# A change to a kernel

A Trainium2 kernel in raw Bass. Each change is traced through the code before it is run; then its result is given, and at the end why.

## The inputs

From the reference program:

~~~python
D_MODEL = 1024
BATCH = 1
SEQ = 512
DEPTH = 2
GRID_W = 64
CTX_LEN = 256
EXPAND = 2
D_INNER = EXPAND * D_MODEL
HG_HEAD_DIM = 128
HG_HEADS = D_INNER // HG_HEAD_DIM
HG_STREAMS = 5
FT_GROUPS = 8
FT_GROUP_DIM = D_INNER // FT_GROUPS
CHUNK = 64
N_MIXERS = 2
N_HGRN = (DEPTH + 1) // 2
N_FOURIER = DEPTH // 2
EPS = 1e-6
DEPTH_2 = 1
N_META = 16
D_RNN = 1024
N_RNN_HEADS = 4
RNN_HEAD_DIM = D_RNN // N_RNN_HEADS
RNN_CONV_WIDTH = 4
RG_LRU_C = 8.0
D_CONV = 1024
CONV_WIDTH = 31
D_FF = 2816
FFN_RESIDUAL_WEIGHT = 0.5
IN_SIZES = (D_RNN, D_RNN, D_CONV, D_CONV, D_MODEL, D_MODEL)
IN_TOTAL = sum(IN_SIZES)
IN_SPLITS = tuple(int(v) for v in np.cumsum(IN_SIZES)[:-1])
_drawn_inputs = setup_inputs
def setup_inputs(seed=0):
    out = dict(first_inputs(seed))
    for name, value in second_inputs(seed + 1).items():
        if name != "x":
            out[name + "_2"] = value
    return out
def setup_inputs(seed=0):
    import zlib
    import numpy as np
    out = dict(_drawn_inputs(seed))
    spreads = {}
    factors = {'ctx': 7.924,
     'c_ctx': 8.0,
     'ada_b': 4.779,
     'norm_g': 3.14,
     'hg_lb_logits': 6.511,
     'hg_norm_g': 4.358,
     'ffn1_norm_2': 6.461,
     'mix_norm_2': 6.388,
     'b_in_2': 9.824,
     'rnn_conv_b_2': 12.127,
     'rg_b_a_2': 61.123,
     'rg_b_x_2': 49.451,
     'conv_dw_b_2': 64.0,
     'conv_ln_g_2': 61.368,
     'conv_ln_b_2': 200.0,
     'conv_b_proj_2': 200.0,
     'ffn2_norm_2': 21.987,
     'final_norm_2': 21.067}
    for name, (base, spread) in spreads.items():
        noise = np.random.default_rng([zlib.crc32(name.encode()), seed]).standard_normal(out[name].shape)
        drawn = base * np.exp(spread * noise) if base else spread * noise
        out[name] = __import__('jax').numpy.asarray(drawn.astype(out[name].dtype))
    for name, factor in factors.items():
        out[name] = (out[name] * factor).astype(out[name].dtype)
    return out
~~~

## The kernel

This version passes the check below. Parts that the changes do not touch are left out, as marked.

~~~python
from contextlib import ExitStack
import numpy as np
import concourse.bass as bass
from concourse import mybir
F32 = mybir.dt.float32
F32R = mybir.dt.float32r
I32 = mybir.dt.int32
ALU = mybir.AluOpType
ACT = mybir.ActivationFunctionType
ds = bass.ds
P = 128
D = 1024
KD = D // P
E = 2048
HEADS = E // P
T = 512
TT = T // P
TC = 256
# ... lines 19 to 21 left out
GROUPS = 8
META = 16
TM = META + T
HALF = TM // 2
# ... lines 26 to 31 left out
EPS = 1e-6
# ... lines 33 to 40 left out
VEC = {}
_at = 0
for _n, _s in _sizes:
    VEC[_n] = _at
    _at += _s
NVEC = _at
PER = {"head": 25 + 2 * (KD - 1), "mix": 74}
WIDE = (0, 1, 2, 3, 4, 5, 7, 8, 10, 11, 12, 13)
RG_A, RG_X = 6, 9
ORDER = ((0, 1, 2, 3, 4), (1, 0, 5, 4, 3))
class Own:
    def __init__(self, eng, sem):
        self.eng, self.sem, self.base, self.i, self.per, self.n = eng, sem, 0, 0, 0, 0
    def mark(self, instruction):
        instruction.then_inc(self.sem, 1)
        self.n += 1
    def wait(self, lag=0):
        self.eng.wait_ge(self.sem, self.i * self.per + self.base + self.n - lag)
    def link(self, instruction):
        self.mark(instruction)
        self.wait()
    def enter(self, i, per):
        self.base += self.n
        self.n, self.i, self.per = 0, i, per
    def leave(self, trips):
        assert self.n == self.per, f"{self.sem.name}: {self.n} signals an iteration, not {self.per}"
        self.base += trips * self.per
        self.n, self.i, self.per = 0, 0, 0
class Region:
    def __init__(self, nc, start):
        self.nc, self.at, self.start = nc, start, start
    def take(self, name, shape, dt=F32):
        size = int(np.prod(shape[1:])) * 4
        tensor = self.nc.alloc_sbuf_tensor_at(name, shape, dt, offset=self.at)
        self.at += (size + 31) // 32 * 32
        return tensor
    def over(self):
        return Region(self.nc, self.at)
# ... lines 79 to 87 left out
    (wide, _), (step, m) = a.ap
    return bass.AP(a.tensor, a.offset, [[wide, P], [b.offset - a.offset, 2], [step, m], [0, n]])
def halves(ap):
    return ap.rearrange("p (a b) -> p a b", a=2)
def program(nc, wts, ada_in, gate_in, x_in, ctx_in, meta_in, vec_in, mask_in, ident_in, dft_in, chan_in, out):
    nblocks = wts.shape[0]
    with ExitStack() as top:
        def sem(name):
            return top.enter_context(nc.semaphore(name))
# ... lines 97 to 100 left out
        vec = g.take("vec", [P, NVEC])
        ones_d = g.take("ones_d", [P, P])
        ones_h = g.take("ones_h", [P, P])
        ident = g.take("ident", [P, P])
# ... lines 105 to 110 stand in the diff
        gates = g.take("gates", [P, 16, 2])
        scale = g.take("scale", [P, 3, KD])
        csil = g.take("csil", [P, KD, 2])
        lbt = g.take("lbt", [P, 6, 2 * HEADS])
        rgc = g.take("rgc", [P, 8, KD])
        r = g.over()
# ... lines 117 to 146 left out
        ada_raw = (r_tail.take("ada_raw0", [P, 4, BLK]), h_tail.take("ada_raw1", [P, 12, BLK]))
        ada_row = r_tail.take("ada_row", [2, 4, T])
# ... lines 149 to 159 stand in the diff
        u_hi, u_lo = f.take("u_hi", [P, 2, T], F32R), f.take("u_lo", [P, 2, T], F32R)
        p_hi, p_lo = f.take("p_hi", [P, 2, T], F32R), f.take("p_lo", [P, 2, T], F32R)
        o_sb, yf, yg = f.take("o_sb", [P, 256]), f.take("yf", [P, T]), f.take("yg", [P, T])
# ... lines 163 to 174 stand in the diff
        mk = m.over()
        cv = mk.take("cv", [P, KD, T])
# ... lines 177 to 183 left out
        pp, odd_taps = mk.take("pp", [P, 2, TM]), n2["tmp"][:, 1, 0:T]
        m = m.over()
        mg_hi, mg_lo = m.take("mg_hi", [P, KD, T], F32R), m.take("mg_lo", [P, KD, T], F32R)
        mt, centred_sq = m.take("mt", [P, 2, T]), m.take("centred_sq", [P, KD, T])
        m = b.over()
        fin = m.take("fin", [P, KD, T])
        ps = top.enter_context(nc.psum_tensor("ps", [P, 8, T], F32))
        w_loaded = [sem(f"w_loaded{s}") for s in range(2)]
# ... lines 192 to 198 stand in the diff
        ident_in_s = sem("ident_loaded")
        ADA_LOADS = [(ada_raw[0][:], 0, 4), (ada_raw[1][:, 0:4], 4, 8), (ada_raw[1][:, 4:8], 8, 12),
                     (ada_raw[1][:, 8:12], 12, 16)]
        ada_part = sem("ada_part")
        ada_loaded = [sem(f"ada_loaded{n}") for n in range(len(ADA_LOADS))]
        gate_loaded, gate_used = sem("gate_loaded"), sem("gate_used")
        consts_set = sem("consts_set")
        small = {e: sem(f"small_{e}") for e in ("act", "dve")}
        own_s = {e: sem(f"own_{e}") for e in ("act", "dve")}
        ada_done, ada_copied = sem("ada_done"), sem("ada_copied")
# ... lines 209 to 211 left out
        gates_ready = sem("gates_ready")
        k_grown, k_woven = sem("k_grown"), sem("k_woven")
        y_ready, y_hi_ready = sem("y_ready"), sem("y_hi_ready")
        y_cut = sem("y_cut")
        z_taken = sem("z_taken")
        def residual_sems(tag):
            return {k: sem(f"{tag}_{k}") for k in ("res", "sq", "add")}
        def norm_sems(tag):
# ... lines 220 to 232 stand in the diff
        ln_pe, ln_act, ln_dve = sem("ln_pe"), sem("ln_act"), sem("ln_dve")
        ln_norm, ln_silu, ln_hi, ln_lo = [sem(f"ln_{n}") for n in ("norm", "silu", "hi", "lo")]
        conv_done = sem("conv_done")
        YA = {"res": sem("projection_read")}
        mg_sum, mg_hi_s, mg_lo_s = sem("mg_sum"), sem("mg_hi_done"), sem("mg_lo_done")
        def col(name, j, n=1):
            return vec[:, ds(VEC[name] + j, n)]
        def row(t, j):
            return t[:, j] if isinstance(j, int) else t[:, ds(j, 1)].rearrange("p a n -> p (a n)")
# ... lines 242 to 246 left out
            def enter(self, i, per):
                self.i, self.per = i, per
            def leave(self, trips):
                self.base += trips * self.per
                self.i = self.per = 0
            def slot(self, k):
                return k % 2, self.i * (self.per // 2) + (self.base // 2 + k // 2)
            def wait_done(self, eng, k):
                s, use = self.slot(k)
                eng.wait_ge(w_used[s], use + 2)
        block = top.enter_context(nc.Block())
        @block.sync
        def _(sp):
# ... lines 260 to 269 left out
        def _(pool):
# ... lines 271 to 273 left out
            with pool.Fori(0, HEADS) as i:
                pool.wait_ge(gate_used, i + 1)
                pool.dma_start(gate_raw[:], gate_in[ds(i, 1)].rearrange("a p n -> p (a n)")
                               ).then_inc(gate_loaded, 16)
            pool.wait_ge(w_used[1], 3 * HEADS + 1)
            pool.dma_start(x1[:], x_in).then_inc(x1_in_s, 16)
# ... lines 280 to 298 stand in the diff
                        last = nc.tensor.matmul(o, w, xp, start=start and n == 0,
                                                stop=stop and n == 2)
                return last
            def take(k):
                s, use = st.slot(k)
                pe.wait_ge(lo_ready[s], use + 2)
                return s
            def tiles(s, outs, xs, ks, start, stop, first=0):
                for n, k in enumerate(ks):
                    c = slice((first + n) * P, (first + n + 1) * P)
                    last = three(outs, w_hi[:, s, c], w_lo[:, s, c], *xs(k),
                                 start=start and n == 0, stop=stop and n == len(ks) - 1)
                return last
            def whole(hi, lo, a=0, b=T):
                return lambda k: ([hi[:, k, a:b]], [lo[:, k, a:b]])
            def halved(hi, lo):
                return lambda k: ([hi[:, k, 0:HALF], hi[:, k, HALF:TM]],
# ... lines 316 to 323 stand in the diff
                                                start=True, stop=True)
                else:
                    last = nc.tensor.matmul(ps[:, 6, 0:n], ones_d[:], src[:, 0:n], start=True, stop=True)
                last.then_inc(N["mean"], 1)
            def tile_cols(t):
                return slice(t * P, (t + 1) * P)
            pe.sem_inc(w_used[0], 1)
            pe.sem_inc(w_used[1], 1)
            pe.sem_inc(gate_used, 1)
# ... lines 333 to 352 left out
            def as_cut(N, xs, earlier=0):
                def of(k):
                    pe.wait_ge(N["lo"], k + 1 + earlier)
                    return xs(k)
                return of
            def pe_head(i, j):
                def free(k):
                    pe.wait_ge(acc_free, i * 6 + (k + 1))
                def begin_output(k, part):
                    xs = whole(y_hi, y_lo)
# ... lines 363 to 368 left out
                def project(k, part):
# ... lines 370 to 374 left out
                    if part == "a":
                        s = take(k)
                        free(k)
                        xs = whole(h_hi, h_lo)
                        tiles(s, [ps[:, a]], as_cut(N0, xs) if j is None and k == 0 else xs, range(4), True, False)
                    elif part == "b":
                        xs = whole(h_hi, h_lo)
# ... lines 382 to 385 left out
                    elif part == "c":
                        xs = whole(hc_hi, hc_lo, 0, TC)
# ... lines 388 to 481 left out
            def residual(R, trips, nb, xs, n, nk=KD, done=0):
                with pe.Fori(0, trips) as i:
                    st.enter(i, 2 * nb)
                    for a in range(2):
                        o = bank2(2 * a) if n == TM else [ps[:, 2 * a]]
                        for q in range(nb):
                            s = take(a * nb + q)
                            if q == 0:
                                pe.wait_ge(R["res"], i * 2 + (done + a + 1))
                            tiles(s, o, xs, range(q * KD, q * KD + nk), q == 0, q == nb - 1
                                  ).then_inc(w_used[s], 1)
                st.leave(trips)
# ... lines 494 to 496 left out
                tiles(s, [ps[:, k]], as_cut({"lo": y_cut}, whole(y_hi, y_lo)), range(8, 16), False, True
                      ).then_inc(w_used[s], 1)
# ... lines 499 to 501 left out
            def pe_group(i, j):
                def project(k):
# ... lines 504 to 507 left out
                    xs = whole(g_hi, g_lo)
# ... lines 509 to 544 left out
            with pe.Fori(0, GROUPS - 1) as j:
                st.enter(j, 4)
                pe_group(j + 1, j)
            st.leave(GROUPS - 1)
# ... lines 549 to 583 stand in the diff
                for k in range(14):
                    s = take(k)
                    if k in WIDE:
                        p_ = WIDE.index(k)
                        pe.wait_ge(mx_acc, i * 14 + 3 + (WIDE[p_ - 2] if p_ > 1 else WIDE[p_ - 2] - 14))
                        xs = halved(n_hi, n_lo) if k < 6 else whole(n_hi, n_lo, META, TM)
                        o = bank2(2 * (p_ % 2)) if k < 6 else [ps[:, 2 * (p_ % 2)]]
                        tiles(s, o, xs if k else as_cut(NMIX, xs), range(KD), True, True).then_inc(w_used[s], 1)
# ... lines 592 to 603 left out
            for k in range(KD):
                if k == KD - 1:
                    pe.wait_ge(conv_done, 1)
                last = nc.tensor.matmul(ps[:, 6], ones_d[:], cv[:, k], start=k == 0, stop=k == KD - 1)
            last.then_inc(ln_pe, 1)
            residual(YA, 1, 1, whole(a_hi, a_lo), T, done=4)
            for k in range(KD):
                pe.wait_ge(ln_act, k + 1)
                last = nc.tensor.matmul(ps[:, 7], ones_d[:], centred_sq[:, k], start=k == 0, stop=k == KD - 1)
            last.then_inc(ln_pe, 1)
            residual(YA, 1, 1, whole(a_hi, a_lo), T, done=6)
# ... lines 615 to 634 stand in the diff
                act.wait_ge(w_used[s], use + 1)
                run(w_hi[:, s], w_raw[:, s], ACT.Copy).then_inc(hi_ready[s], 1)
            def after(k):
                st.wait_done(act, k)
# ... lines 639 to 647 stand in the diff
                    run(hi(k), tmp(k), ACT.Identity, bias=shift(k)).then_inc(N["hi"], 1)
            def squares(R, src, sq):
                for k in range(KD):
                    if k:
                        act.wait_ge(R["add"], k)
                    run(sq, src(k), ACT.Square).then_inc(R["sq"], 1)
            def square_one(R, m_, src, sq, credit):
                act.wait_ge(R["res"], m_ + (1 + credit))
                act.wait_ge(R["add"], m_ + 2)
                run(sq, src, ACT.Square).then_inc(R["sq"], 1)
# ... lines 658 to 665 stand in the diff
            act.wait_ge(consts_set, 2)
            run(lbt[:, 1:3], lbt[:, 1:3], ACT.Exp).then_inc(small["act"], 1)
            act.wait_ge(consts_set, 3)
            run(rgc[:, 1], rgc[:, 0], ACT.Exp, scale=-1.0).then_inc(small["act"], 1)
            act.wait_ge(x_in_s, 16)
            squares(R0, lambda k: x0[:, k], st_sq[:])
            act.wait_ge(xc_in_s, 16)
            act.wait_ge(R0["add"], KD)
            squares(R0C, lambda k: xc[:, k], st_sq[:, 0:TC])
# ... lines 675 to 681 left out
            def act_head(i, j, f):
# ... lines 683 to 686 left out
                def stage(k):
# ... lines 688 to 691 left out
                    if k == 3:
                        s, _ = st.slot(5)
# ... lines 694 to 782 left out
            def residual(R, trips, nb, src, sq, sums, ahead=True, done=0):
                def one(i):
                    for a in range(2):
                        for q in range(nb):
                            if ahead or not isinstance(i, int):
                                after(a * nb + q)
                        if sums:
                            square_one(R, i * 2 + (a + done), src(i * 2 + (a + done)), sq, 2)
# ... lines 791 to 819 left out
            def act_group(i, j):
# ... lines 821 to 836 left out
                def hi(n, dst, src):
                    if j is not None:
                        pe(n)
                        run(dst, src, ACT.Copy).then_inc(act_ft, 1)
# ... lines 841 to 868 left out
            with act.Fori(0, GROUPS - 1) as j:
                st.enter(j, 4)
# ... lines 871 to 916 stand in the diff
                def out_of(k, dst, func, bias):
                    n = TM if k < 6 else T
                    b0 = 2 * (WIDE.index(k) % 2)
                    acc = ps[:, b0:b0 + 2, 0:HALF] if n == TM else ps[:, b0]
                    run(halves(dst) if n == TM else dst, acc, func, bias=bias).then_inc(mx_acc, 1)
                def heads_out(dst, bias):
                    for a in range(2):
                        last = run(halves(dst[:, a]), ps[:, 4 + 2 * a:6 + 2 * a, 0:HALF], ACT.Sigmoid,
                                   bias=col(bias, i * 2 + a))
# ... lines 926 to 990 left out
            for a in range(2):
                after(a)
                for k in range(4 * a, 4 * a + 4):
                    act.wait_ge(ln_norm, k + 1)
                    run(cv[:, k], cv[:, k], ACT.Silu, bias=col("ln_b", k)).then_inc(ln_silu, 1)
                    act.wait_ge(ln_silu, k + 1)
                    run(n_hi[:, k, 0:T], cv[:, k], ACT.Copy).then_inc(ln_hi, 1)
            st.leave(1)
            with act.Fori(0, KD // 2) as i:
                st.enter(i, 2)
                for a in range(2):
                    after(a)
# ... lines 1003 to 1027 stand in the diff
                tt(w_lo[:, s], w_raw[:, s], w_hi[:, s].bitcast(F32), ALU.subtract).then_inc(lo_ready[s], 1)
            def after(k):
                cut(k + 2)
            def sum_squares(R, n, acc, sq):
                for k in range(n):
                    dve.wait_ge(R["sq"], k + 1)
                    if k:
                        dve.wait_ge(R["add"], k)
                        tt(acc, acc, sq, ALU.add).then_inc(R["add"], 1)
                    else:
                        v.tensor_copy(acc, sq).then_inc(R["add"], 1)
            def norm_apply(N, src, gain, shift, tmp, rt_, hi, lo, inverted=False):
                if not inverted:
                    dve.wait_ge(N["root"], 1)
                    own.link(v.reciprocal(rt_, rt_))
                for k in range(KD + 1):
                    if k < KD:
                        if k > 1:
                            dve.wait_ge(N["lo"], k - 1)
                        stt(tmp(k), src(k), gain(k), rt_, ALU.mult, ALU.mult).then_inc(N["tmp"], 1)
                    if k:
                        dve.wait_ge(N["hi"], k)
                        stt(lo(k - 1), tmp(k - 1), shift(k - 1), hi(k - 1).bitcast(F32), ALU.add, ALU.subtract
                            ).then_inc(N["lo"], 1)
# ... lines 1052 to 1054 left out
            def add_square(R, m_, acc, sq):
                dve.wait_ge(R["sq"], m_ + 1)
                dve.wait_ge(R["add"], m_ + 1)
                tt(acc, acc, sq, ALU.add).then_inc(R["add"], 1)
            def close_sums(R, N, acc, sq):
                dve.wait_ge(R["sq"], KD + 1)
                dve.wait_ge(R["add"], KD + 1)
                tt(acc, acc, sq, ALU.add).then_inc(N["sum"], 1)
            for s in range(2):
                dve.sem_inc(lo_ready[s], 1)
            for R in (RC, RF, RM, RD1, RD2, *RP.values()):
                dve.sem_inc(R["res"], 2)
# ... lines 1067 to 1078 stand in the diff
            own.link(tt(lbt[:, 0], lb[:, 0], lb[:, 1], ALU.max))
            tt(lbt[:, 1:3], lb, lbt[:, 0:1].broadcast_to([P, 2, 2 * HEADS]), ALU.subtract).then_inc(consts_set, 1)
            lam = vec[:, VEC["lam"]:VEC["lam"] + KD]
            own.link(ts(rgc[:, 0], lam, -1.0, None, ALU.mult))
            tt(rgc[:, 0], rgc[:, 0], lam, ALU.max).then_inc(consts_set, 1)
            dve.wait_ge(small["act"], 2)
            own.link(tt(lbt[:, 3], lbt[:, 1], lbt[:, 2], ALU.add))
            own.link(v.reciprocal(lbt[:, 3], lbt[:, 3]))
            own.link(tt(lbt[:, 4], lbt[:, 1], lbt[:, 3], ALU.mult))
            own.mark(ts(lbt[:, 5], lbt[:, 4], -1.0, 1.0, ALU.mult, ALU.add))
            dve.wait_ge(small["act"], 3)
            z, w, w2, p_ = rgc[:, 1], rgc[:, 2], rgc[:, 3], rgc[:, 4]
# ... lines 1091 to 1104 left out
            dve.sem_inc(N0["sum"], 1)
            sum_squares(R0C, KD, st_sum[:, 1, 0:TC], st_sq[:, 0:TC])
            dve.wait_ge(R0C["add"], KD)
            dve.sem_inc(N0C["sum"], 1)
# ... lines 1109 to 1135 left out
            def dve_head(i, j, f):
# ... lines 1137 to 1143 left out
                def modulation():
# ... lines 1145 to 1150 left out
                    for n in range(KD):
                        for a, raw in enumerate((gate_raw[:], w_raw[:, s])):
                            src = raw[:, n * P:(n + 1) * P]
# ... lines 1154 to 1206 left out
                def passed(g_):
                    pe((12, 14, 16)[g_])
                    whole_tile = tree(LEVELS)
                    acc = ps[:, 4 + g_ % 2].rearrange("p (x c) -> p x c", c=P)
# ... lines 1211 to 1292 left out
            def residual(R, trips, nb, out_row, factor, n, sums, N=None, ahead=True, done=0):
                if sums and not done:
                    open_sums(R, *sums)
                def one(i, cuts):
                    for a in range(2):
                        for q in range(nb):
                            if cuts:
                                after(a * nb + q)
                        st.wait_done(dve, a * nb + nb - 1)
                        m_ = i * 2 + (a + done)
                        r_ = out_row(m_)
                        acc = ps[:, 2 * a:2 * a + 2, 0:HALF] if n == TM else ps[:, 2 * a]
                        r_ = halves(r_) if n == TM else r_
                        stt(r_, acc, factor(m_), r_, ALU.mult, ALU.add).then_inc(R["res"], 1)
                        if sums:
                            add_square(R, m_, *sums)
# ... lines 1309 to 1342 left out
            def dve_group(i, j):
                def lo(n, dst, src, hi):
                    if j is not None:
                        dve.wait_ge(act_ft, j * 8 + n)
                        tt(dst, src, hi.bitcast(F32), ALU.subtract).then_inc(dve_ft, 1)
# ... lines 1348 to 1377 left out
            with dve.Fori(0, GROUPS - 1) as j:
                st.enter(j, 4)
                own.enter(j, 2)
                dve_group(j + 1, j)
# ... lines 1382 to 1426 stand in the diff
            after(0)
            with dve.Fori(0, KD // 2) as i:
# ... lines 1429 to 1436 left out
                def tap(a, t):
                    dst = (row(cv, i * 2 + a), odd_taps)[t % 2]
                    src = vpad[:, META + t:META + t + T]
# ... lines 1440 to 1448 left out
                    if t == DW - 1:
                        own.wait()
                        dst = row(cv, i * 2 + a)
# ... lines 1452 to 1456 left out
                def product(a):
# ... lines 1458 to 1468 left out
                for t in range(RW):
                    for a in range(2):
                        src = xpad[:, a, t:t + TM]
# ... lines 1472 to 1528 left out
            def gated(i, a, done):
# ... lines 1530 to 1559 left out
            with dve.Fori(0, KD // 2) as i:
                st.enter(i, 2)
                for a in range(2):
# ... lines 1563 to 1565 left out
                    stt(mt[:, a], ps[:, 2 * a], col("cpb", m_), row(gate[:, 1], m_), ALU.add, ALU.mult
                        ).then_inc(YA["res"], 1)
                    dve.wait_ge(YA["res"], i * 2 + (a + KD + 3))
                    tt(mt[:, a], mt[:, a], row(gate[:, 0], m_), ALU.add).then_inc(mg_sum, 1)
# ... lines 1570 to 1580 stand in the diff
                stt(fin[:, k], hb[:, k, META:TM], col("out_g", k), n2["sq"][:, 0, 0:T], ALU.mult, ALU.mult
                    ).then_inc(NOUT["lo"], 1)
def _cols(a):
    return np.asarray(a).reshape(-1, P).T
def _blocks(w, ks=None):
    w = np.asarray(w)
    k, m = w.shape[0] // P, w.shape[1] // P
    tiles = w.reshape(k, P, m, P).transpose(2, 1, 0, 3)
# ... lines 1589 to 1596 left out
def _stream(i):
# ... lines 1598 to 1612 left out
    def feed_forward(name):
        gu, down = _blocks(i[name + "_w_gu_2"][0])[0], _blocks(i[name + "_w_down_2"][0], FF_GROUPS)
        blocks, at = [], 0
        for n, d in zip(FF_GROUPS, down):
            for j in range(at, at + n):
                blocks += [gu[j], gu[FT + j]]
            blocks += list(d)
            at += n
        return blocks
# ... lines 1622 to 1666 left out
    return masks, np.eye(P, dtype=np.float32), np.ascontiguousarray(seq), np.ascontiguousarray(chan)
# ... lines 1668 to 1684 left out
~~~

## The check

Each version is built for the chip and then run in the instruction-level simulator with its race detector on. The run must end, and the outputs must be finite and agree with the reference within bounds. A version can fail by a data race, a semaphore race, a deadlock, NaN or inf, wrong values, a read of memory that it has not written, or a refusal by the build. The simulator fills memory that was never written with NaN and refuses most reads of bytes that still belong to an earlier tile.

## Change 1, to the kernel above

~~~diff
--- before.py
+++ after.py
@@ -105,6 +105,7 @@
         eps = g.take("eps", [P, 1])
         zero = g.take("zero", [P, 1])
         tiny = g.take("tiny", [P, 1])
+        eps_sq = g.take("eps_sq", [P, 1])
         unused = g.take("unused", [P, 1])
         ada0 = g.take("ada0", [P, 16, 2])
         ada1 = g.take("ada1", [P, 16, 2])
@@ -149,11 +150,19 @@
         f = r.over()
         x1 = f.take("x1", [P, KD, T])
         n1 = {k: f.take(f"n1_{k}", [P, 2 if k == "tmp" else 1, T]) for k in ("sum", "sq", "tmp")}
+        f_in = f.over()
         g_hi, g_lo = f.take("g_hi", [P, KD, T], F32R), f.take("g_lo", [P, KD, T], F32R)
         F_hi = f.take("F_hi", [P, TT, T], F32R)
         F_lo = f.take("F_lo", [P, TT, T], F32R)
         C_hi = f.take("C_hi", [P, 2, 2, 2, P], F32R)
         C_lo = f.take("C_lo", [P, 2, 2, 2, P], F32R)
+        q = f_in.over()
+        xg_hi, xg_lo = q.take("xg_hi", [P, KD, TM], F32R), q.take("xg_lo", [P, KD, TM], F32R)
+        hid1_hi, hid1_lo = q.take("hid1_hi", [P, 8, TM], F32R), q.take("hid1_lo", [P, 8, TM], F32R)
+        sg1, hid1 = q.take("sg1", [P, TM]), q.take("hid1", [P, TM])
+        both_sum, rate1 = q.take("both_sum", [P, TM]), q.take("rate1", [P, TM])
+        meta, meta_g = q.take("meta", [P, KD, META]), q.take("meta_g", [P, KD, META])
+        fgain, fgain_sq = q.take("fgain", [P, KD]), q.take("fgain_sq", [P, KD])
         raw = f.over()
         F_raw, C_raw = raw.take("F_raw", [P, TT, T]), raw.take("C_raw", [P, 2, 2, 2, P])
         u_st, zf_st = f.take("u_st", [P, 2, T]), f.take("zf_st", [P, 2, T])
@@ -163,12 +172,12 @@
         b = g.over()
         hb = b.take("hb", [P, KD, TM])
         n2 = {k: b.take(f"n2_{k}", [P, 2 if k == "tmp" else 1, TM]) for k in ("sum", "sq", "tmp")}
-        squares8 = b.over().take("squares8", [P, KD, TM])
         n_hi, n_lo = b.take("n_hi", [P, KD, TM], F32R), b.take("n_lo", [P, KD, TM], F32R)
         assert b.at <= r.at
         m = b.over()
         hid_hi, hid_lo = m.take("hid_hi", [P, 8, TM], F32R), m.take("hid_lo", [P, 8, TM], F32R)
         sg, hid = m.take("sg", [P, TM]), m.take("hid", [P, TM])
+        rate2 = m.take("rate2", [P, TM])
         m = b.over()
         a_hi, a_lo = m.take("a_hi", [P, KD, T], F32R), m.take("a_lo", [P, KD, T], F32R)
         gate = m.take("gate", [P, 2, KD, T])
@@ -192,7 +201,6 @@
         hi_ready = [sem(f"hi_ready{s}") for s in range(2)]
         lo_ready = [sem(f"lo_ready{s}") for s in range(2)]
         w_used = [sem(f"w_used{s}") for s in range(2)]
-        phase_over = sem("phase_over")
         vec_in_s, x_in_s, xc_in_s, const_in_s, dft_in_s, chan_in_s, x1_in_s, meta_in_s, out_s = [
             sem(n) for n in ("vec_loaded", "x_loaded", "ctx_loaded", "const_loaded", "dft_loaded",
                              "chan_loaded", "x1_loaded", "meta_loaded", "out_stored")]
@@ -220,13 +228,14 @@
             return {k: sem(f"{tag}_{k}") for k in ("sum", "mean", "root", "tmp", "hi", "lo")}
         N0, N0C, N1, NFIN, NF1, NMIX, NF2, NOUT = [
             norm_sems(t) for t in ("n0", "n0c", "n1", "nfin", "nf1", "nmix", "nf2", "nout")]
-        R0, R0C, RC, RF, RA, RD1, RM, RD2 = [
-            residual_sems(t) for t in ("r0", "r0c", "rc", "rf", "ra", "rd1", "rm", "rd2")]
+        R0, R0C, RC, RF, RD1, RM, RD2 = [
+            residual_sems(t) for t in ("r0", "r0c", "rc", "rf", "rd1", "rm", "rd2")]
+        meta_scaled, meta_hi = sem("meta_scaled"), sem("meta_hi")
         ft_acc, pe_ft, act_ft, dve_ft = sem("ft_acc"), sem("pe_ft"), sem("act_ft"), sem("dve_ft")
         dft_split = {e: sem(f"dft_split_{e}") for e in ("act", "dve")}
         ffn = {}
         for f_ in ("f1", "f2"):
-            sems = {k: sem(f"{f_}_{k}") for k in ("gate", "up", "hi", "lo")}
+            sems = {k: sem(f"{f_}_{k}") for k in ("scaled", "gate", "up", "product", "hi", "lo")}
             ffn |= {f"{f_}{c}": (sems, n_ * 8) for n_, c in enumerate("abc")}
         RP = {t: {"res": sem(f"{t}_res")} for t in ("f1a", "f1b", "f2a", "f2b")}
         mx_acc, mx_act, mx_dve = sem("mx_acc"), sem("mx_act"), sem("mx_dve")
@@ -280,19 +289,14 @@
             pool.wait_ge(y_cut, HEADS)
             pool.dma_start(F_raw[:], dft_in).then_inc(dft_in_s, 16)
             pool.dma_start(C_raw[:], chan_in).then_inc(chan_in_s, 16)
-            pool.wait_ge(NFIN["mean"], 1)
-            pool.dma_start(hb[:, :, 0:META], meta_in).then_inc(meta_in_s, 16)
+            pool.wait_ge(dve_ft, GROUPS * 8 + 1)
+            pool.dma_start(meta[:], meta_in).then_inc(meta_in_s, 16)
             pool.wait_ge(NOUT["lo"], KD)
             pool.dma_start(out, fin[:]).then_inc(out_s, 16)
             pool.wait_ge(out_s, 16)
         @block.tensor
         def _(pe):
             st = Stream()
-            over = [0]
-            def phase_end():
-                over[0] += 1
-                pe.drain().then_inc(phase_over, 1)
-                pe.wait_ge(phase_over, 3 * over[0])
             def three(outs, whi, wlo, xhi, xlo, start, stop):
                 for n, (w, x) in enumerate(((whi, xhi), (whi, xlo), (wlo, xhi))):
                     for o, xp in zip(outs, x):
@@ -316,8 +320,11 @@
                                   [lo[:, k, 0:HALF], lo[:, k, HALF:TM]])
             def bank2(b):
                 return [ps[:, b, 0:HALF], ps[:, b + 1, 0:HALF]]
-            def mean(N, n, src):
-                pe.wait_ge(N["sum"], 1)
+            def mean(N, n, src, added=None):
+                if added:
+                    pe.wait_ge(added["add"], KD + 1)
+                else:
+                    pe.wait_ge(N["sum"], 1)
                 if n == TM:
                     for q in range(2):
                         last = nc.tensor.matmul(ps[:, 6 + q, 0:HALF], ones_d[:], src[:, q * HALF:(q + 1) * HALF],
@@ -549,35 +556,45 @@
             pe_group(None, GROUPS - 1)
             pe.wait_ge(dve_ft, GROUPS * 8 + 1)
             residual(RF, KD // 2, 2, whole(y_hi, y_lo), T)
-            mean(NFIN, T, n1["sum"][:, 0])
-            for k in range(KD):
-                pe.wait_ge(RA["sq"], k + 1)
-                for q in range(2):
-                    last = nc.tensor.matmul(ps[:, 6 + q, 0:HALF], ones_d[:], squares8[:, k, q * HALF:(q + 1) * HALF],
-                                            start=k == 0, stop=k == KD - 1)
-            last.then_inc(NF1["mean"], 1)
-            def feed_forward(tags, N, last_tag, n):
-                inner = halved(n_hi, n_lo) if n == TM else whole(n_hi, n_lo, META, TM)
-                xs = as_cut(N, inner)
-                hs = halved(hid_hi, hid_lo) if n == TM else whole(hid_hi, hid_lo, META, TM)
+            def feed_forward(tags, N, last_tag, n, x_, h_, late_mean):
+                halves_ = n == TM
+                inner = halved(*x_) if halves_ else whole(*x_, META, TM)
+                hs = halved(*h_) if halves_ else whole(*h_, META, TM)
+                arriving = as_cut(N, inner)
+                def first(k):
+                    if k == KD - 2:
+                        late_mean()
+                    return arriving(k)
+                def one(S, i, before, xs):
+                    st.enter(i, 2)
+                    for k, reader in ((0, "scaled"), (1, "up")):
+                        s = take(k)
+                        if k and before_R:
+                            pe.wait_ge(before_R["res"], KD + 2)
+                        pe.wait_ge(S[reader], i + (before + 1))
+                        o = bank2(2 * k) if halves_ else [ps[:, 2 * k]]
+                        tiles(s, o, inner if k else xs, range(KD), True, True).then_inc(w_used[s], 1)
+                before_R = None
                 for tag, count in zip(tags, FF_GROUPS):
                     S, before = ffn[tag]
-                    with pe.Fori(0, count) as i:
-                        st.enter(i, 2)
-                        for k, reader in ((0, "gate"), (1, "up")):
-                            s = take(k)
-                            if k and before:
-                                pe.wait_ge(before_R["res"], KD + 2)
-                            pe.wait_ge(S[reader], i + (before + 1))
-                            o = bank2(2 * k) if n == TM else [ps[:, 2 * k]]
-                            tiles(s, o, xs if k == 0 else inner, range(KD), True, True).then_inc(w_used[s], 1)
-                    st.leave(count)
+                    early = 0 if before else 1
+                    if early:
+                        one(S, 0, 0, first)
+                        if halves_:
+                            pe.wait_ge(RF["add"], KD + 1)
+                            nc.tensor.matmul(ps[:, 4], ones_d[:], n1["sum"][:, 0], start=True, stop=True
+                                             ).then_inc(NFIN["mean"], 1)
+                        st.leave(1)
+                    with pe.Fori(0, count - early) as i:
+                        one(S, i, before + early, inner)
+                    st.leave(count - early)
                     R = RP.get(tag, last_tag)
-                    pe.wait_ge(S["gate"], before + count + 1)
+                    pe.wait_ge(S["scaled"], before + count + 1)
                     residual(R, KD // 2, 1, as_cut(S, hs, before + 1), n, count)
                     pe.wait_ge(R["res"], KD + (2 if tag == tags[-1] else 1))
                     before_R = R
-            feed_forward(("f1a", "f1b", "f1c"), NF1, RD1, TM)
+            feed_forward(("f1a", "f1b", "f1c"), NF1, RD1, TM, (xg_hi, xg_lo), (hid1_hi, hid1_lo),
+                         lambda: mean(NF1, TM, both_sum, RF))
             mean(NMIX, TM, n2["sum"][:, 0])
             with pe.Fori(0, KD // 2) as i:
                 st.enter(i, 14)
@@ -615,20 +632,14 @@
             residual(YA, KD // 2, 1, as_cut({"lo": ln_lo}, whole(n_hi, n_lo)), T, done=8)
             pe.wait_ge(YA["res"], 2 * KD + 2)
             residual(RM, KD // 2, 1, as_cut({"lo": mg_lo_s}, whole(mg_hi, mg_lo)), T)
-            mean(NF2, T, n2["sum"][:, 0])
-            phase_end()
-            feed_forward(("f2a", "f2b", "f2c"), NF2, RD2, T)
+            feed_forward(("f2a", "f2b", "f2c"), NF2, RD2, T, (n_hi, n_lo), (hid_hi, hid_lo),
+                         lambda: mean(NF2, T, n2["sum"][:, 0], RM))
             mean(NOUT, T, n2["sum"][:, 0])
         @block.scalar
         def _(act):
             st = Stream()
-            over = [0]
             own = Own(act, own_s["act"])
             run = nc.scalar.activation
-            def phase_end():
-                over[0] += 1
-                act.drain().then_inc(phase_over, 1)
-                act.wait_ge(phase_over, 3 * over[0])
             def cut(k):
                 s, use = st.slot(k)
                 act.wait_ge(w_loaded[s], use * 16 + 16)
@@ -639,9 +650,9 @@
                 cut(k + 2)
             def fetch_root():
                 run(unused[:], eps[:], ACT.Sqrt)
-            def root(N, acc, rt_):
+            def root(N, acc, rt_, floor=eps[:]):
                 act.wait_ge(N["mean"], 1)
-                run(rt_, acc, ACT.Sqrt, bias=eps[:]).then_inc(N["root"], 1)
+                run(rt_, acc, ACT.Sqrt, bias=floor).then_inc(N["root"], 1)
             def norm_hi(N, hi, tmp, shift):
                 for k in range(KD):
                     act.wait_ge(N["tmp"], k + 1)
@@ -658,8 +669,6 @@
             for sem_ in (acc_free, ft_acc, mx_acc):
                 act.sem_inc(sem_, 2)
             act.sem_inc(act_scan, ACT_SCAN)
-            for tag in ("f1a", "f2a"):
-                act.sem_inc(ffn[tag][0]["gate"], 1)
             act.wait_ge(vec_in_s, 16)
             run(csil[:], vec[:, VEC["c"]:VEC["c"] + 2 * KD].rearrange("p (k n) -> p k n", n=2), ACT.Silu
                 ).then_inc(small["act"], 1)
@@ -871,46 +880,49 @@
                 act_group(j + 1, j)
             st.leave(GROUPS - 1)
             act_group(None, GROUPS - 1)
-            residual(RF, KD // 2, 2, lambda m_: row(x1, m_), n1["sq"][:, 0], True)
+            def raw_residual(R, N, trips, nb, src, hi, gain, sq):
+                for i in range(trips):
+                    st.enter(0, 2 * nb)
+                    for a in range(2):
+                        for q in range(nb):
+                            after(a * nb + q)
+                        m_ = i * 2 + a
+                        act.wait_ge(R["res"], m_ + 3)
+                        run(hi(m_), src(m_), ACT.Identity, bias=zero[:], scale=gain(m_)).then_inc(N["hi"], 1)
+                        act.wait_ge(R["add"], m_ + 1)
+                        run(sq, src(m_), ACT.Square).then_inc(R["sq"], 1)
+                    st.leave(1)
+            act.wait_ge(meta_scaled, 1)
+            run(xg_hi[:, :, 0:META], meta_g[:], ACT.Copy).then_inc(meta_hi, 1)
+            raw_residual(RF, NF1, KD // 2, 2, lambda m_: row(x1, m_), lambda m_: row(xg_hi, m_)[:, META:TM],
+                         lambda m_: fgain[:, ds(m_, 1)], n1["sq"][:, 0])
             fetch_root()
-            act.wait_ge(NFIN["sum"], 1)
-            root(NFIN, ps[:, 6], n1["sq"][:, 0])
-            act.wait_ge(meta_in_s, 16)
-            for k in range(KD):
-                act.wait_ge(RA["res"], k + 1)
-                run(squares8[:, k], hb[:, k], ACT.Square).then_inc(RA["sq"], 1)
-            def block_norm(N, n):
+            root(NF1, ps[:, 6:8, 0:HALF], halves(rate1[:]), eps_sq[:])
+            root(NFIN, ps[:, 4], n1["sq"][:, 0])
+            def block_norm(N):
                 fetch_root()
                 act.wait_ge(N["sum"], 1)
-                if n == TM:
-                    root(N, ps[:, 6:8, 0:HALF], halves(n2["sq"][:, 0]))
-                    norm_hi(N, lambda k: n_hi[:, k], lambda k: n2["tmp"][:, k % 2], lambda k: zero[:])
-                else:
-                    root(N, ps[:, 6], n2["sq"][:, 0, 0:T])
-                    norm_hi(N, lambda k: n_hi[:, k, META:TM], lambda k: n2["tmp"][:, k % 2, 0:T],
-                            lambda k: zero[:])
-            def feed_forward(tags, last_R, n, last):
+                root(N, ps[:, 6:8, 0:HALF], halves(n2["sq"][:, 0]))
+                norm_hi(N, lambda k: n_hi[:, k], lambda k: n2["tmp"][:, k % 2], lambda k: zero[:])
+            def feed_forward(tags, last_R, n, last, gated, product, hi):
                 c0 = TM - n
                 for tag, count in zip(tags, FF_GROUPS):
                     S, before = ffn[tag]
                     with act.Fori(0, count) as i:
                         st.enter(i, 2)
                         after(0)
-                        acc = ps[:, 0:2, 0:HALF] if n == TM else ps[:, 0]
-                        dst = halves(sg[:]) if n == TM else sg[:, 0:n]
-                        act.wait_ge(S["up"], i + (before + 1))
-                        run(dst, acc, ACT.Silu).then_inc(S["gate"], 1)
+                        act.wait_ge(S["scaled"], i + (before + 2))
+                        run(gated[:, 0:n], gated[:, 0:n], ACT.Silu).then_inc(S["gate"], 1)
                         after(1)
-                        act.wait_ge(S["up"], i + (before + 2))
-                        run(row(hid_hi, i)[:, c0:TM], hid[:, 0:n], ACT.Copy).then_inc(S["hi"], 1)
+                        act.wait_ge(S["product"], i + (before + 1))
+                        run(row(hi, i)[:, c0:TM], product[:, 0:n], ACT.Copy).then_inc(S["hi"], 1)
                     st.leave(count)
                     final = tag == tags[-1]
                     residual(last_R if final else RP[tag], KD // 2, 1,
                              lambda m_: row(hb, m_)[:, c0:TM], n2["sq"][:, 0, 0:n], final,
                              not (final and last))
-            block_norm(NF1, TM)
-            feed_forward(("f1a", "f1b", "f1c"), RD1, TM, False)
-            block_norm(NMIX, TM)
+            feed_forward(("f1a", "f1b", "f1c"), RD1, TM, False, sg1, hid1, hid1_hi)
+            block_norm(NMIX)
             with act.Fori(0, KD // 2) as i:
                 st.enter(i, 14)
                 own.enter(i, 4)
@@ -1003,25 +1015,20 @@
                     act.wait_ge(mg_sum, i * 2 + (a + 1))
                     run(row(mg_hi, i * 2 + a), mt[:, a], ACT.Copy).then_inc(mg_hi_s, 1)
             st.leave(KD // 2)
-            residual(RM, KD // 2, 1, lambda m_: row(hb, m_)[:, META:TM], n2["sq"][:, 0, 0:T], True)
-            act.wait_ge(NF2["sum"], 1)
-            phase_end()
-            block_norm(NF2, T)
-            feed_forward(("f2a", "f2b", "f2c"), RD2, T, True)
+            raw_residual(RM, NF2, KD // 2, 1, lambda m_: row(hb, m_)[:, META:TM], lambda m_: row(n_hi, m_)[:, META:TM],
+                         lambda m_: col("ffn2_g", m_), n2["sq"][:, 0, 0:T])
+            fetch_root()
+            root(NF2, ps[:, 6], rate2[:, 0:T])
+            feed_forward(("f2a", "f2b", "f2c"), RD2, T, True, sg, hid, hid_hi)
             fetch_root()
             act.wait_ge(NOUT["sum"], 1)
             root(NOUT, ps[:, 6], n2["sq"][:, 0, 0:T])
         @block.vector
         def _(dve):
             st = Stream()
-            over = [0]
             own = Own(dve, own_s["dve"])
             v = nc.vector
             tt, ts, stt = v.tensor_tensor, v.tensor_scalar, v.scalar_tensor_tensor
-            def phase_end():
-                over[0] += 1
-                dve.drain().then_inc(phase_over, 1)
-                dve.wait_ge(phase_over, 3 * over[0])
             def cut(k):
                 s, use = st.slot(k)
                 dve.wait_ge(hi_ready[s], use + 1)
@@ -1067,12 +1074,14 @@
             dve.sem_inc(dve_ft, 1)
             dve.sem_inc(YA["res"], 2)
             for tag in ("f1a", "f2a"):
+                dve.sem_inc(ffn[tag][0]["scaled"], 1)
                 dve.sem_inc(ffn[tag][0]["up"], 1)
                 dve.sem_inc(ffn[tag][0]["lo"], 1)
             v.memset(ones_d[:], 1.0 / D)
             v.memset(ones_h[:], 1.0 / P)
             v.memset(eps[:], EPS)
             v.memset(tiny[:], 2.0 ** -100)
+            v.memset(eps_sq[:], EPS * EPS)
             v.memset(zero[:], 0.0).then_inc(consts_set, 1)
             dve.wait_ge(vec_in_s, 16)
             lb = vec[:, VEC["lb"]:VEC["lb"] + 4 * HEADS].rearrange("p (n c) -> p n c", n=2)
@@ -1382,45 +1391,101 @@
             st.leave(GROUPS - 1)
             own.leave(GROUPS - 1)
             dve_group(None, GROUPS - 1)
-            residual(RF, KD // 2, 2, lambda m_: row(x1, m_), lambda m_: row(gates, m_ + KD)[:, 0:1], T,
-                     (n1["sum"][:, 0], n1["sq"][:, 0]), NFIN)
-            dve.wait_ge(NFIN["root"], 1)
-            own.link(v.reciprocal(n1["sq"][:, 0], n1["sq"][:, 0]))
-            for k in range(KD):
-                stt(hb[:, k, META:TM], x1[:, k], col("final_g", k), n1["sq"][:, 0], ALU.mult, ALU.mult
-                    ).then_inc(RA["res"], 1)
-            dve.wait_ge(RA["res"], KD)
-            dve.sem_inc(NF1["sum"], 1)
-            def block_norm(N, name, n):
+            def raw_residual(R, N, trips, nb, src, factor, gain, hi, lo, add):
+                with dve.Fori(0, trips) as i:
+                    st.enter(i, 2 * nb)
+                    for a in range(2):
+                        for q in range(nb):
+                            after(a * nb + q)
+                        st.wait_done(dve, a * nb + nb - 1)
+                        m_ = i * 2 + a
+                        stt(src(m_), ps[:, 2 * a], factor(m_), src(m_), ALU.mult, ALU.add).then_inc(R["res"], 1)
+                        dve.wait_ge(N["hi"], m_ + 1)
+                        stt(lo(m_), src(m_), gain(m_), hi(m_).bitcast(F32), ALU.mult, ALU.subtract
+                            ).then_inc(N["lo"], 1)
+                        dve.wait_ge(R["sq"], m_ + 1)
+                        dve.wait_ge(R["add"], m_ + 1)
+                        add(m_).then_inc(R["add"], 1)
+                st.leave(trips)
+            def spread(a, n):
+                return vec[:, VEC[a]:VEC[a] + KD].unsqueeze(2).broadcast_to([P, KD, n])
+            def gains(a):
+                return vec[:, VEC[a]:VEC[a] + KD]
+            dve.wait_ge(meta_in_s, 16)
+            tt(meta_g[:], meta[:], spread("ffn1_g", META), ALU.mult).then_inc(meta_scaled, 1)
+            own.mark(tt(fgain[:], gains("final_g"), gains("ffn1_g"), ALU.mult))
+            own.mark(tt(fgain_sq[:], gains("final_g"), gains("final_g"), ALU.mult))
+            own.link(v.memset(both_sum[:, META:TM], 0.0))
+            own.mark(ts(fgain_sq[:], fgain_sq[:], EPS, None, ALU.add))
+            own.mark(v.memset(n1["sum"][:, 0], 0.0))
+            dve.wait_ge(meta_hi, 1)
+            own.link(tt(xg_lo[:, :, 0:META], meta_g[:], xg_hi[:, :, 0:META].bitcast(F32), ALU.subtract))
+            own.link(tt(meta_g[:], meta[:], meta[:], ALU.mult))
+            for n in (4, 2):
+                own.link(tt(meta_g[:, 0:n], meta_g[:, 0:n], meta_g[:, n:2 * n], ALU.add))
+            own.link(tt(both_sum[:, 0:META], meta_g[:, 0], meta_g[:, 1], ALU.add))
+            ts(both_sum[:, 0:META], both_sum[:, 0:META], KD * (EPS - EPS * EPS), None, ALU.add
+               ).then_inc(RF["add"], 1)
+            def add_both(m_):
+                tt(n1["sum"][:, 0], n1["sum"][:, 0], n1["sq"][:, 0], ALU.add)
+                return stt(both_sum[:, META:TM], n1["sq"][:, 0], fgain_sq[:, ds(m_, 1)], both_sum[:, META:TM],
+                           ALU.mult, ALU.add)
+            raw_residual(RF, NF1, KD // 2, 2, lambda m_: row(x1, m_), lambda m_: row(gates, m_ + KD)[:, 0:1],
+                         lambda m_: fgain[:, ds(m_, 1)], lambda m_: row(xg_hi, m_)[:, META:TM],
+                         lambda m_: row(xg_lo, m_)[:, META:TM], add_both)
+            def block_norm(N, name):
+                norm_apply(N, lambda k: hb[:, k], lambda k: col(name, k), lambda k: zero[:],
+                           lambda k: n2["tmp"][:, k % 2], n2["sq"][:, 0], lambda k: n_hi[:, k], lambda k: n_lo[:, k])
+            def feed_forward(tags, last_R, N, n, last, rate_, gated, product, hi, lo, meanwhile):
                 c0 = TM - n
-                norm_apply(N, lambda k: hb[:, k, c0:TM], lambda k: col(name, k), lambda k: zero[:],
-                           lambda k: n2["tmp"][:, k % 2, 0:n], n2["sq"][:, 0, 0:n],
-                           lambda k: n_hi[:, k, c0:TM], lambda k: n_lo[:, k, c0:TM])
-            def feed_forward(tags, last_R, N, n, last):
-                c0 = TM - n
+                def one(S, j, before, aside, passed=0):
+                    i = j + passed
+                    acc = [ps[:, 2 * k:2 * k + 2, 0:HALF] if n == TM else ps[:, 2 * k] for k in range(2)]
+                    g_, p_, r_ = [halves(t_[:]) if n == TM else t_[:, 0:n] for t_ in (gated, product, rate_)]
+                    st.enter(j, 2)
+                    st.wait_done(dve, 0)
+                    tt(g_, acc[0], r_, ALU.mult).then_inc(S["scaled"], 1)
+                    after(0)
+                    aside()
+                    st.wait_done(dve, 1)
+                    dve.wait_ge(S["lo"], i + (before + 1))
+                    tt(p_, acc[1], r_, ALU.mult).then_inc(S["up"], 1)
+                    dve.wait_ge(S["gate"], i + (before + 1))
+                    dve.wait_ge(S["up"], i + (before + 2))
+                    tt(product[:, 0:n], product[:, 0:n], gated[:, 0:n], ALU.mult).then_inc(S["product"], 1)
+                    after(1)
+                    dve.wait_ge(S["hi"], i + (before + 1))
+                    tt(row(lo, i)[:, c0:TM], product[:, 0:n], row(hi, i)[:, c0:TM].bitcast(F32),
+                       ALU.subtract).then_inc(S["lo"], 1)
                 for tag, count in zip(tags, FF_GROUPS):
                     S, before = ffn[tag]
-                    with dve.Fori(0, count) as i:
-                        st.enter(i, 2)
-                        after(0)
-                        after(1)
-                        st.wait_done(dve, 1)
-                        dve.wait_ge(S["gate"], i + (before + 2))
-                        dve.wait_ge(S["lo"], i + (before + 1))
-                        acc = ps[:, 2:4, 0:HALF] if n == TM else ps[:, 2]
-                        a, b_ = (halves(hid[:]), halves(sg[:])) if n == TM else (hid[:, 0:n], sg[:, 0:n])
-                        tt(a, acc, b_, ALU.mult).then_inc(S["up"], 1)
-                        dve.wait_ge(S["hi"], i + (before + 1))
-                        tt(row(hid_lo, i)[:, c0:TM], hid[:, 0:n], row(hid_hi, i)[:, c0:TM].bitcast(F32),
-                           ALU.subtract).then_inc(S["lo"], 1)
-                    st.leave(count)
+                    early = 0 if before else len(meanwhile)
+                    for n_, aside in enumerate(meanwhile[0:early]):
+                        one(S, 0, before, aside, n_)
+                        st.leave(1)
+                    with dve.Fori(0, count - early) as i:
+                        one(S, i, before, lambda: None, early)
+                    st.leave(count - early)
                     final = tag == tags[-1]
                     sums = (n2["sum"][:, 0, 0:n], n2["sq"][:, 0, 0:n]) if final else None
                     residual(last_R if final else RP[tag], KD // 2, 1, lambda m_: row(hb, m_)[:, c0:TM],
                              lambda m_: 0.5, n, sums, N, not (final and last))
-            block_norm(NF1, "ffn1_g", TM)
-            feed_forward(("f1a", "f1b", "f1c"), RD1, NMIX, TM, False)
-            block_norm(NMIX, "mix_g", TM)
+            def invert_final():
+                dve.wait_ge(NFIN["root"], 1)
+                own.link(v.reciprocal(n1["sq"][:, 0], n1["sq"][:, 0]))
+            def final_norm(ks):
+                def of():
+                    for k in ks:
+                        own.mark(stt(hb[:, k, META:TM], x1[:, k], col("final_g", k), n1["sq"][:, 0],
+                                     ALU.mult, ALU.mult))
+                    if ks[-1] == KD - 1:
+                        own.link(v.tensor_copy(hb[:, :, 0:META], meta[:]))
+                return of
+            dve.wait_ge(NF1["root"], 1)
+            own.link(v.reciprocal(rate1[:], rate1[:]))
+            feed_forward(("f1a", "f1b", "f1c"), RD1, NMIX, TM, False, rate1, sg1, hid1, hid1_hi, hid1_lo,
+                         (lambda: None, invert_final, final_norm(range(0, 4)), final_norm(range(4, KD))))
+            block_norm(NMIX, "mix_g")
             own.mark(v.memset(vpad[:, 0:DW - 1], 0.0))
             own.link(v.memset(xpad[:, :, 0:RW - 1], 0.0))
             st.enter(0, 14)
@@ -1570,11 +1635,15 @@
                     dve.wait_ge(mg_hi_s, m_ + 1)
                     tt(row(mg_lo, m_), mt[:, a], row(mg_hi, m_).bitcast(F32), ALU.subtract).then_inc(mg_lo_s, 1)
             st.leave(KD // 2)
-            residual(RM, KD // 2, 1, lambda m_: row(hb, m_)[:, META:TM], lambda m_: 1.0, T,
-                     (n2["sum"][:, 0, 0:T], n2["sq"][:, 0, 0:T]), NF2)
-            phase_end()
-            block_norm(NF2, "ffn2_g", T)
-            feed_forward(("f2a", "f2b", "f2c"), RD2, NOUT, T, True)
+            total, square = n2["sum"][:, 0, 0:T], n2["sq"][:, 0, 0:T]
+            v.memset(total, 0.0).then_inc(RM["add"], 1)
+            raw_residual(RM, NF2, KD // 2, 1, lambda m_: row(hb, m_)[:, META:TM], lambda m_: 1.0,
+                         lambda m_: col("ffn2_g", m_), lambda m_: row(n_hi, m_)[:, META:TM],
+                         lambda m_: row(n_lo, m_)[:, META:TM], lambda m_: tt(total, total, square, ALU.add))
+            dve.wait_ge(NF2["root"], 1)
+            own.link(v.reciprocal(rate2[:, 0:T], rate2[:, 0:T]))
+            feed_forward(("f2a", "f2b", "f2c"), RD2, NOUT, T, True, rate2, sg, hid, hid_hi, hid_lo,
+                         (lambda: None,))
             dve.wait_ge(NOUT["root"], 1)
             own.link(v.reciprocal(n2["sq"][:, 0, 0:T], n2["sq"][:, 0, 0:T]))
             for k in range(KD):
~~~

### Trace

**1. Inventory, in diff order.**
- `eps_sq` [P,1] is added.
- `f_in` overlay adds `xg_*`, `hid1_*`, `sg1`, `hid1`, `both_sum`, `rate1`, `meta`, `meta_g`, `fgain`, `fgain_sq` over `g_hi`..`C_lo` and beyond. `squares8` goes; `rate2` comes.
- `phase_over` and `RA` go. `meta_scaled`, `meta_hi`, and the ffn sems `scaled` and `product` come.
- Pool: the meta load goes to `meta` after `dve_ft`.
- PE: `mean` gets `added`. The feed-forward starts straight after RF and RM, with its mean inside the first gate tile. NFIN mean goes to bank 4, and `phase_end` goes.
- ACT: `raw_residual`, `root` with a floor, in-place Silu on SBUF.
- DVE: meta preparation, `raw_residual`, rate multiplies, `aside` work.

**2. Is the algebra right?** Two chained RMS norms give x·g·f/sqrt(mean(x²(g²+EPS))+EPS²). `fgain_sq` = g²+EPS, the floor is `eps_sq`, and `fgain` is final_g·ffn1_g. For meta columns the wanted value is mean(meta²)+EPS. The added `KD * (EPS - EPS * EPS)` on 128 partitions, times 1/1024, gives EPS−EPS², and the floor restores EPS. The values agree.

**3. Meta preparation on DVE.** `fgain`, `fgain_sq` and `both_sum` are marked before `own.link(v.memset(both_sum...))` waits for all of them. `meta_g` is overwritten by the squares only after `dve.wait_ge(meta_hi, 1)` and the linked `xg_lo`. The tree adds tiles 4..7 to 0..3, then 2..3 to 0..1, then 0+1, each linked. The last `ts` raises `RF["add"]` to 1. The `n1["sum"]` memset is covered by the next link.

**4. Counts of RF.** `add` is 1, and eight `add_both` make 9 = KD+1, which `mean(..., RF)` and the NFIN matmul wait for. `res` starts at 2. ACT at m=0 waits 3, at m=7 waits 10; DVE gives 2+8=10. ACT's square waits `add` >= m+1, so `n1["sq"]` is not overwritten under its reader. In `add_both` the unmarked `tt` stands before the signalled `stt` on the same FIFO engine, so the next `wait_ge(R["add"], m_+1)` covers it.

**5. Can the early mean deadlock?** PE stops at k=6 of the first gate tile for `add` >= 9. DVE's m=7 needs `w_used` of PE's last RF block (already issued), ACT's hi and the square. None needs the gate tile. `root(NF1)` then follows the mean, and NFIN's matmul comes after the tile with no wait on DVE beyond `add`. DVE reaches `invert_final` at pass 1, after two scaled gates; NFIN mean needs only the first gate tile. No cycle.

**6. Feed-forward counts.** Tag a, i=0: PE waits `scaled` >= 1 and `up` >= 1, both preset. DVE raises `scaled` to 2; ACT waits 0+0+2 and raises `gate` to 1. DVE waits `lo` >= 1 (preset), writes `up` = 2, waits `gate` >= 1 and `up` >= 2, then raises `product` to 1. ACT waits 1 and raises `hi` to 1; DVE raises `lo` to 2. At i=5 all shift by five. With `before` 0, 8, 16 the sequence continues across tags. PE does 1+(count−1) trips, DVE 4+(count−4) in f1a and 1+(count−1) in f2a. `st.enter(0, 2)` with `st.leave(1)` moves the base by 2 each. Streams agree. ACT's `after(0)` precedes its wait on `scaled`, and DVE's `after(0)` follows the `scaled` signal, so neither holds the other.

**7. PSUM banks from RF to f1a.** The first gate tile writes banks 0 and 1; bank 0 was read by DVE at m=6. Which line keeps them apart? RF has nb=2. In trip 3, DVE issues `after(0)`, `after(1)`, stt(m=6), then `after(2)`, which is `cut(4)`, feed-forward block 0. So `take(0)` waits on a `lo_ready` signalled behind stt(m=6) on an in-order engine. Bank 0 is safe. The up tile writes bank 2, read at m=7; by then the gate tile waited for NF1 `lo` >= 8, issued after stt(m=7). Safe too. Banks 6, 7 and 4 follow `dve_ft` and `RF["add"]`.

**8. The same join from RM to f2a, where nb=1.** PE's last trip is i=3:
- a=0 writes `ps[:, 0]` for m=6.
- a=1 waits `R["res"]` >= 3·2+(0+1+1) = 8. With preset 2, that means m=0..5 have been read. It writes bank 2 for m=7.

Then the first f2a gate tile runs `take(0)`, `pe.wait_ge(S["scaled"], 1)` (preset by `sem_inc`), and `as_cut` for k=0: NF2 `lo` >= 1, which m=0 satisfied long before. It writes `o = [ps[:, 2 * k]]` with k=0, bank 0, `start=True`.

DVE in trip 3, a=0: `after(0)` is `cut(2)`. With two blocks a trip, that is block 8, the feed-forward's block 0. Only afterwards come `st.wait_done(dve, 0)` and `stt(src(m_), ps[:, 2 * a], ...)` for m=6. So the `lo_ready` that `take(0)` needs is signalled before stt(m=6), unlike in step 7.

**9. Does something else order it?** `hi_ready` comes from ACT after `wait_done`, which shows PE's m=6 write, not DVE's read. `mg_lo_s` belongs to the earlier loop. `late_mean` waits `RM["add"]` >= 9, but only at k=6, after six k-steps have written bank 0. NF2 `lo` >= 7, the first value implying the read of m=6, is likewise asked at k=6. Formerly the next tile stood behind `mean(NF2)`, which waited for `sum`, and `phase_end`; both are gone from this place. Between tags the code has `pe.wait_ge(R["res"], KD + 1)`; RM has no such line. Hence PE's write of bank 0 and DVE's read of bank 0 for m=6 are unordered. The Trainium skill's PSUM page says same-bank, same-quadrant access by two engines is not arbitrated and needs a semaphore.

**10. How close in time?** PE has m=7's 24 matmuls between, and DVE needs one cut and one stt, so the values may usually survive. DVE can nevertheless lag, and no semaphore expresses the order.

**11. Remaining places.** `RM["add"]` gets 1 from the memset and eight more. Bank 2 at f2a is protected by NF2 `lo` >= 8. `rate2` lies over the old `gate`, whose DVE reads precede RM. `meta` lies over the `p_*` area; the load waits `dve_ft` >= 65, and the deciding group lines are left out. `final_norm` marks are collected by the link on the meta copy, and `hb` is read only in the later residual. Operands are legal: each DVE instruction has at most one PSUM input.

**12. Weighing.** The only fault found is the unordered pair of step 8, a PSUM write against a read at the RM to f2a seam. Values, counts and the build look sound. The forecast is that the race detector reports bank 0 there. The remaining doubt is whether its ordering rule counts the pair when simulated times lie apart.

Verdict before the run: it fails with a data race (chance of passing: 24 in 100).

### Result

The version failed with a data race.

~~~text
PsumBankConflict: PSUM bank conflict (core 0): PE WRITE(ps) and the earlier DVE READ(ps) both use PSUM bank 0, partitions 0-31, and nothing orders them: the earlier instruction is DVE instruction #2183 and engine PE is only synchronized with DVE instructions through #2182.
Prior Instruction I-8480 : DVE TensorScalarPtr out=[dt.float32@hb_136_set:R[DVE_tmp_8478][[4224, 128], [1, 512]]] in=[dt.float32@ps_set:[[4096, 128], [1, 512]], 1, dt.float32@hb_136_set:R[DVE_tmp_8478][[4224, 128], [1, 512]]] op0=AluOpType.mult reverse0=False op1=AluOpType.add reverse1=False apply_transpose=False is_tensor_scalar_addr=False is_scalar_tensor_tensor=True is_tensor_tensor_scan=False negate_second_output=False  update:S[rm_res]++1
Current Instruction I-3659 :  PE Matmult wait:S[nf2_lo]>=1 out=[dt.float32@ps_set:[[4096, 128], [1, 512]]] in=[dt.float32r@n_hi_140_set+16:[[4224, 128], [1, 512]], dt.float32r@w_hi_50_set:[[2048, 128], [1, 128]]] start_tensor_calc=True stop_tensor_calc=False tile_size=(128, 128) tile_position=(0, 0) 
~~~

## Trying a fix

Step 8 found this fault. The matmul waiting `nf2_lo` >= 1 is the first f2a gate tile into bank 0; DVE #2183, raising `rm_res`, is the m=6 read. PE must count that read: preset 2 plus seven reads makes KD + 1 = 9.

~~~diff
--- before.py
+++ after.py
@@ -633,4 +633,5 @@
             pe.wait_ge(YA["res"], 2 * KD + 2)
             residual(RM, KD // 2, 1, as_cut({"lo": mg_lo_s}, whole(mg_hi, mg_lo)), T)
+            pe.wait_ge(RM["res"], KD + 1)
             feed_forward(("f2a", "f2b", "f2c"), NF2, RD2, T, (n_hi, n_lo), (hid_hi, hid_lo),
                          lambda: mean(NF2, T, n2["sum"][:, 0], RM))
~~~

At 9 the read for m=6 is complete, so bank 0 is free; bank 2 stays covered by NF2 `lo` >= 8 before the up tile. The wait stands after PE has issued both last RM blocks, so DVE needs nothing from PE behind it and no cycle arises. The later increment to 10 comes from the same engine in order. What remains is a fault in f2a to f2c that this stop hid. Chance of passing: 88 in 100.

The patched version passed the check.

The run confirms that waiting for `RM["res"]` at `KD + 1` orders the first f2a gate tile after the m=6 read; the patched version was not run on a chip. The patch cures the fault. It gives up only the chance for that tile to start before the read, and no part of the change is undone. The RF seam needs no such line, because step 7's order stands.

## Why change 1 failed

The deciding rule, from the message and the Trainium skill's PSUM page, is that two engines on one bank and quadrant must be ordered. Before the change, `mean(NF2, ...)`, with its wait on `sum`, and `phase_end` stood ahead of the tile and protected bank 0. A chip does not arbitrate, so an overlap would raise `PSUM_COLLISION` and can give wrong data. How often it would overlap was not run.

The trace in hindsight. Steps 8 and 9 decided it: the first placed the cut before the read, the second eliminated the other waits. One detail of step 5 is false: NFIN's mean does not need only the first gate tile, because its matmul stands after `one(S, 0, 0, first)`, which issues the first up tile too. That up tile waits only for the preset `up` and for weights that DVE cuts inside RF, and it reads the cuts that `as_cut` has already waited for, so the finding of no cycle stands. Step 10's "the values may usually survive" was a guess about timing, and no run settles it. Step 11 rested on left-out group lines for the `meta` load; the patched version keeps that load and passes. The first result settles the doubt of step 12, since the detector does count a pair that no semaphore orders.

To carry over. When a mean or a phase barrier between two PE phases is removed, find, for each bank that the next phase writes, the wait that proves that the last read of it is complete. A weight-ready signal proves this only if it is ordered after that read, which in this kernel depends on the number of blocks per output.
